# A change to a kernel

A Trainium2 kernel in Tile. Each change is traced through the code before it is run; then its result is given, and at the end why.

## The inputs

From the reference program:

~~~python
D_MODEL = 2048
BATCH = 1
SEQ = 512
DEPTH = 1
N_MIXERS = 4
N_SWA = (DEPTH + 3) // N_MIXERS
N_RWKV = (DEPTH + 2) // N_MIXERS
N_MLSTM = (DEPTH + 1) // N_MIXERS
N_FOX = DEPTH // N_MIXERS
SWA_HEAD_DIM = 64
SWA_HEADS = D_MODEL // SWA_HEAD_DIM
SWA_KV_HEADS = SWA_HEADS // 8
SWA_GROUP = SWA_HEADS // SWA_KV_HEADS
SWA_WIDTH = SWA_HEADS * SWA_HEAD_DIM
SWA_KV_WIDTH = SWA_KV_HEADS * SWA_HEAD_DIM
SWA_IN = 2 * SWA_WIDTH + 2 * SWA_KV_WIDTH
SWA_WINDOW = 128
SWA_BLOCK = 128
REL_BUCKETS = 32
REL_MAX_DIST = 128
RWKV_HEAD_DIM = 64
RWKV_HEADS = D_MODEL // RWKV_HEAD_DIM
RWKV_DECAY_LORA = 96
RWKV_AAA_LORA = 96
RWKV_N_MIX = 6
MLSTM_HEADS = 8
MLSTM_V_DIM = D_MODEL // MLSTM_HEADS
MLSTM_QK_DIM = MLSTM_V_DIM // 2
MLSTM_QK_WIDTH = MLSTM_HEADS * MLSTM_QK_DIM
MLSTM_V_WIDTH = MLSTM_HEADS * MLSTM_V_DIM
MLSTM_IN = 2 * MLSTM_QK_WIDTH + 3 * MLSTM_V_WIDTH + 2 * MLSTM_HEADS
MLSTM_CHUNK = 128
FOX_HEAD_DIM = 64
FOX_HEADS = D_MODEL // FOX_HEAD_DIM
FOX_BLOCK = 128
def setup_inputs(seed=0):
    out = dict(first_inputs(seed))
    for name, value in second_inputs(seed + 1).items():
        if name != "x":
            out[name + "_2"] = value
    return out
def setup_inputs(seed=0):
    import zlib
    import numpy as np
    out = dict(_drawn_inputs(seed))
    spreads = {}
    factors = {'swa_norm': 4.766,
     'swa_q_gain': 8.0,
     'swa_k_gain': 8.0,
     'swa_sinks': 8.0,
     'attn_norm_w_2': 4.489,
     'diff_subln_w_2': 7.967,
     'mla_q_norm_w_2': 8.0,
     'mla_kv_norm_w_2': 8.0,
     'final_norm_w_2': 2.865}
    for name, (base, spread) in spreads.items():
        noise = np.random.default_rng([zlib.crc32(name.encode()), seed]).standard_normal(out[name].shape)
        drawn = base * np.exp(spread * noise) if base else spread * noise
        out[name] = __import__('jax').numpy.asarray(drawn.astype(out[name].dtype))
    for name, factor in factors.items():
        out[name] = (out[name] * factor).astype(out[name].dtype)
    return out
~~~

## The kernel

This version passes the check below. Parts that the changes do not touch are left out, as marked.

~~~python
from contextlib import ExitStack
import math
import concourse.bass as bass
import concourse.tile as tile
from concourse import mybir
from concourse._compat import with_exitstack
from concourse.masks import make_identity
F32 = mybir.dt.float32
F32R = mybir.dt.float32r
ACTF = mybir.ActivationFunctionType
ALU = mybir.AluOpType
AX = mybir.AxisListType
PSUM = bass.MemoryType.PSUM
DRAM = bass.MemoryType.DRAM
D = 2048
KT = 16
S = 512
NTB = 4
META = 16
LK = S + META
HALF = LK // 2
# ... lines 22 to 25 left out
RATE_V, RATE_QK, RATE_G = 0.7, 0.55, 0.5
def f32(ap):
    return ap.bitcast(F32)
@with_exitstack
def mixer_kernel(ctx, tc, x, rel_bias, swa_norm, w_in1, q_gain, k_gain, sinks, w_out1,
# ... lines 31 to 33 left out
    class Pools:
        def __init__(self):
            self.open = {}
        def __call__(self, name, bufs=1, side=None, space=None):
# ... lines 38 to 42 left out
            else:
                kw["reuse_waits"] = "tile"
# ... lines 45 to 48 left out
        def close(self, *names):
            for n in names:
                self.open.pop(n).__exit__(None, None, None)
    NORM1 = nc.vector
    ctx.enter_context(tc.manual_schedule())
    P = Pools()
# ... lines 55 to 57 left out
    ps_pj = P("ps_pj", bufs=4, space=PSUM)
# ... lines 59 to 62 left out
        return ps_pj.tile([128, 512], F32, tag="pj", name="pj")
# ... lines 64 to 73 left out
    ot1_d = dram.tile([KT, 128, S], F32, name="ot1_d")
    ot2_d = dram.tile([KT, 128, S], F32, name="ot2_d")
# ... lines 76 to 78 left out
    def split(h, l, src, scale=None):
        kw = {} if scale is None else {"scale": scale}
        nc.scalar.activation(out=h, in_=src, func=ACTF.Copy, **kw)
        if scale is None:
            nc.vector.tensor_tensor(out=l, in0=src, in1=f32(h), op=ALU.subtract)
        else:
            nc.vector.scalar_tensor_tensor(
                out=l, in0=src, scalar=scale, in1=f32(h), op0=ALU.mult, op1=ALU.subtract)
    def rsqrt_mean(o, ss, n, rows=128):
        w = ss.shape[1]
        nc.gpsimd.tensor_scalar(out=o, in0=ss, scalar1=1.0 / n, scalar2=EPS,
                                op0=ALU.mult, op1=ALU.add)
        nc.gpsimd.tensor_tensor(out=o, in0=o, in1=mhalf[:rows, :w], op=ALU.pow)
    def mm(o, l, r, start, stop):
        nc.tensor.matmul(o, lhsT=l, rhs=r, start=start, stop=stop)
    class Weights:
        def __init__(self):
            self.raws = []
# ... lines 97 to 102 stand in the diff
            per = kper * ndma
            base = len(self.units)
            for r in range(0, nk, per):
                n = min(per, nk - r)
                self.raws.append((src, r, n, width))
# ... lines 108 to 111 left out
        def load(self, r):
            src, k0, n, width = self.raws[r]
            raw = wp.tile([128, 1024], F32, tag="raw", name="raw", bufs=RAWB)
            if len(src.shape) == 2:
                nc.sync.dma_start(
                    out=raw[:, :n * width].rearrange("p (k c) -> p k c", c=width),
                    in_=src[k0 * 128:(k0 + n) * 128, :].rearrange("(k p) c -> p k c", p=128))
            else:
                g = src.shape[1]
                for j in range(n):
                    nc.sync.dma_start(
# ... lines 123 to 143 stand in the diff
    RAWB, WB, LA = 3, 4, 2
    W = Weights()
# ... lines 146 to 182 stand in the diff
        o = [(k, b) for b in range(nb) for k in (0, 1)]
# ... lines 184 to 254 left out
    G1, G2, GQ, GKV, GSUB = 0, 16, 32, 36, 38
# ... lines 256 to 273 stand in the diff
    nc.vector.tensor_copy(out=identr, in_=ident)
# ... lines 275 to 277 left out
    ss1 = xs.tile([128, NTB, 4], F32, name="ss1")
    def squares(xcol, c, ss, pool, t):
        junk = pool.tile([128, 512], F32, tag="junk", name="junk", bufs=1)
# ... lines 281 to 295 left out
    bd = bm_d[0:1, 0:1]
# ... lines 297 to 312 left out
    def misc_b(srow, gq_t, gk_t, relt, hot, outm, lrow):
        nc.vector.tensor_scalar(out=nsink, in0=srow, scalar1=-1.0, scalar2=None, op0=ALU.mult)
        nc.vector.scalar_tensor_tensor(out=gkq, in0=gq_t, scalar=-0.125, in1=gk_t,
# ... lines 316 to 327 stand in the diff
            nc.vector.tensor_tensor(out=ljunk, in0=lrow[:, i * 128:i * 128 + 64],
                                    in1=lrow[:, i * 128 + 64:i * 128 + 128], op=ALU.mult)
            nc.vector.tensor_reduce(out=ldot[:, i:i + 1], in_=ljunk, axis=AX.X, op=ALU.add)
        nc.scalar.activation(out=ldot, in_=ldot, func=ACTF.Exp)
        nc.vector.tensor_tensor(out=nlam, in0=ldot[:, 1:2], in1=ldot[:, 0:1], op=ALU.subtract)
        nc.vector.tensor_scalar(out=nlam, in0=nlam, scalar1=-LAM0, scalar2=None, op0=ALU.add)
    for c in range(1, 3):
# ... lines 335 to 340 stand in the diff
            mi = misc_a()
        if k == 10:
            misc_b(*mi)
        wh, wl = W.get(c_kv, k)
        nx = k + 2
# ... lines 346 to 351 stand in the diff
            mm(kv_ps[b], ah, wh, k == 0, False)
            mm(kv_ps[b], ah, wl, False, False)
            mm(kv_ps[b], al, wh, False, k == KT - 1)
    ssr = xs.tile([128, NTB], F32, name="ssr")
    nc.vector.tensor_reduce(out=ssr, in_=ss1, axis=AX.X, op=ALU.add)
    rsqrt_mean(rstd1, ssr, D)
    P.close("xs")
    p1 = P("p1", side="right")
# ... lines 360 to 362 left out
    def hstat():
        return p1.tile([128, 8], F32, tag="st", name="st", bufs=4)
    def qn_t():
        return p1.tile([128, 512], F32, tag="qn", name="qn", bufs=3)
    def qs_t():
        return p1.tile([128, 8, 2, 64], F32R, tag="qs", name="qs", bufs=3)
# ... lines 369 to 377 left out
        sq = qn_t()
        nc.scalar.activation(out=sq[:, :256], in_=kn, func=ACTF.Square)
        st = hstat()
# ... lines 381 to 394 left out
        def tr(e, dst):
            tp = tpt()
            for g in range(4):
                nc.tensor.transpose(tp[:, g, :].bitcast(F32R),
                                    ks[:, e, g].rearrange("p a b -> p (a b)"), identr)
            if e == 0:
                nc.scalar.activation(out=dst[:, :, t * 128:(t + 1) * 128], in_=tp, func=ACTF.Copy)
            else:
                nc.vector.tensor_copy(out=dst[:, :, t * 128:(t + 1) * 128], in_=tp)
# ... lines 404 to 410 left out
    def swa_bias(g):
        for i in range(2):
            b = p1.tile([128, 4, 256], F32, tag="bias", name="bias", bufs=4)
            h0 = 8 * g + 4 * i
            nc.sync.dma_start(
                out=b,
                in_=bass.AP(tensor=bd.tensor, offset=bd.offset + h0 * 128 * 385 + 127,
                            ap=[[384, 128], [128 * 385, 4], [1, 256]]))
            biases[g, i] = b
    def swa_q(g):
        ps = [pj() for _ in range(NTB)]
# ... lines 422 to 433 stand in the diff
                                        op=ALU.mult)
                qs = qs_t()
                split(qs[:, :, 0, :], qs[:, :, 1, :], qn3)
                qt = p1.tile([128, 8, 128], F32R, tag="qt", name="qt", bufs=6)
                qts[g, t] = qt
                def tr(i):
                    tp = tpt()
                    for h in range(4):
                        nc.tensor.transpose(tp[:, h, :].bitcast(F32R),
                                            qs[:, 4 * i + h].rearrange("p a b -> p (a b)"), identr)
                    if i == 0:
                        nc.scalar.activation(out=qt[:, 0:4, :], in_=tp, func=ACTF.Copy)
# ... lines 446 to 454 stand in the diff
        items = [(g, t, i) for g in range(4) for t in range(NTB) for i in range(2)]
        st = {}
        def s1(n, j):
            g, t, i = items[n]
# ... lines 459 to 468 left out
            h0 = 8 * g + 4 * i
# ... lines 470 to 490 left out
        def norm(n):
            g, t, i = items[n]
            w = 128 if t == 0 else 256
            p, es, sm = st[n]["p"], st[n]["es"], st[n]["sm"]
            nc.vector.tensor_tensor(out=es, in0=es, in1=sm, op=ALU.add)
            nc.vector.reciprocal(out=es, in_=es)
            for b in range(4):
                NORM1.tensor_scalar(out=p[:, b, :w], in0=p[:, b, :w], scalar1=es[:, b:b + 1],
                                    scalar2=None, op0=ALU.mult)
        def s2(n, kb):
            g, t, i = items[n]
            if kb == 0:
                st[n]["pth"] = p1.tile([128, 2, 512], F32R, tag="pth", name="pth", bufs=1)
                st[n]["ptl"] = p1.tile([128, 2, 512], F32R, tag="ptl", name="ptl", bufs=1)
            tp = tpt()
            for b in range(4):
                nc.tensor.transpose(tp[:, b, :], st[n]["p"][:, b, kb * 128:(kb + 1) * 128], ident)
            split(st[n]["pth"][:, kb, :], st[n]["ptl"][:, kb, :], tp.rearrange("p a b -> p (a b)"))
        def s3(n):
            g, t, i = items[n]
            h0 = 8 * g + 4 * i
            nk = 1 if t == 0 else 2
            k0 = max(t - 1, 0)
            pth, ptl = st[n]["pth"], st[n]["ptl"]
            o = ps_pv.tile([128, 512], F32, tag="pv", name="pv")
            for kb in range(nk):
                v = vt[k0 + kb][:, g].rearrange("p a b -> p (a b)")
                mm(o, v, pth[:, kb, :], kb == 0, False)
                mm(o, v, ptl[:, kb, :], False, kb == nk - 1)
            tmp = p1.tile([64, 4, 128], F32, tag="otmp", name="otmp", bufs=1)
            nc.scalar.activation(out=tmp.rearrange("p a b -> p (a b)"), in_=o[64:128, :], func=ACTF.Copy)
# ... lines 522 to 574 stand in the diff
                og["gp"] = P("gp1", side="right")
                og["rb"] = og["gp"].tile([128, S], F32, name="rb1")
                for t in range(NTB):
                    row_bcast(og["rb"][:, t * 128:(t + 1) * 128], rstd1[:, t:t + 1])
            o = og["gp"].tile([128, S], F32, tag="oin", name="oin", bufs=2)
            k = 4 * c + m
            nc.sync.dma_start(out=o, in_=ot1_d[k])
            gate_evac(ps[m], og["rb"], o, 0.5, og["h"][:, k, :], og["l"][:, k, :], og["gp"])
        proj_t(c_g1[c], KT, [(slice(m * 128, (m + 1) * 128),
                              [(ps[m], lambda k: (xh1[:, k, :], xl1[:, k, :]))],
# ... lines 585 to 590 stand in the diff
    xl2 = xb.tile([128, KT, LK], F32R, tag="l", name="xl2")
    xr_p = P("xr", side="right")
    ss2 = xr_p.tile([128, NTB, 4], F32, name="ss2")
    def meta_in():
# ... lines 595 to 598 left out
        def rest():
            nc.scalar.activation(out=mjunk, in_=mt, func=ACTF.Square, accum_out=mss)
            rsqrt_mean(mrstd[:16], mss, D, rows=16)
            mps = ps_tp.tile([128, KT, 16], F32, tag="tp", name="mps")
            for k in range(KT):
                nc.tensor.transpose(mps[:, k, :], mt[:, k * 128:(k + 1) * 128], ident[:16, :16])
            mg = xr_p.tile([128, KT, 16], F32, name="mg")
            nc.vector.tensor_tensor(
                out=mg, in0=mps, in1=gcols[:, G2:G2 + 16].unsqueeze(2).to_broadcast([128, KT, 16]),
                op=ALU.mult)
            split(xh2[:, :, 0:16], xl2[:, :, 0:16], mg)
            row_bcast(rb2[:, 0:16], mrstd, 16)
# ... lines 611 to 643 left out
    B2 = {}
# ... lines 645 to 659 left out
        for nm_, shape, src in (
                ("relm", [128, LK], c_rel), ("mask", [128, LK], c_mask),
                ("cosq", [128, NTB, 32], c_cos[META:, :].rearrange("(t p) c -> p t c", p=128)),
                ("sinq", [128, NTB, 32], c_sin[META:, :].rearrange("(t p) c -> p t c", p=128)),
                ("cosm", [16, 32], c_cos[:META, :]), ("sinm", [16, 32], c_sin[:META, :])):
# ... lines 665 to 667 left out
        B2["rsub"] = p2c.tile([128, 32], F32, name="rsub")
        B2["p2c"] = p2c
        B2["lat"] = lat
    def small(name, n=4):
        return B2["p2c"].tile([128, n], F32, tag="sm_" + name, name=name, bufs=4)
# ... lines 673 to 691 left out
                def tr(k=k):
                    tp = tpt()
                    for t_ in range(NTB):
                        nc.tensor.transpose(tp[:, t_, :], cqn[:, t_, k * 128:(k + 1) * 128], ident)
                    split(B2["cqh"][:, k, :], B2["cql"][:, k, :], tp.rearrange("p a b -> p (a b)"),
                          gcols[:, GQ + k:GQ + k + 1])
# ... lines 698 to 713 left out
        s1 = kst[:n, b:b + 1]
# ... lines 715 to 719 left out
        rsqrt_mean(s1, s1, 256, rows=n)
# ... lines 721 to 750 left out
        src, dst = ((B2["krn"], B2["kph"]), (B2["krl"], B2["kpl"]))[e]
# ... lines 752 to 777 left out
            def tr(i=i):
                tp = tpt()
                for h in range(4):
                    nc.tensor.transpose(tp[:, h, :].bitcast(F32R),
                                        qs[:, 4 * i + h].rearrange("p a b -> p (a b)"), identr)
                dst = B2["qpt"][:, 4 * i:4 * i + 4, t * 128:(t + 1) * 128]
                if i == 0:
                    nc.scalar.activation(out=dst, in_=tp, func=ACTF.Copy)
                else:
                    nc.vector.tensor_copy(out=dst, in_=tp)
# ... lines 788 to 797 left out
    def ckx(k, c):
        c = slice(k * LK + c.start, k * LK + c.stop)
        return B2["ckh"][:, c], B2["ckl"][:, c]
# ... lines 801 to 806 stand in the diff
        kl = p2.tile([128, LK], F32R, tag="mkl", name="mkl", bufs=1)
# ... lines 808 to 813 left out
        def kev():
            for i in range(2):
                c = slice(i * HALF, (i + 1) * HALF)
# ... lines 817 to 822 stand in the diff
            for b0 in (0, 2, 4):
# ... lines 824 to 837 left out
                split(vh[:n, b0:b0 + nb].rearrange("p a b c -> p (a b c)"),
                      vl[:n, b0:b0 + nb].rearrange("p a b c -> p (a b c)"), pv[:n, :nb * 256])
        vh, vl = heads["v"]
        heads["m", h] = (qh, ql, kh, kl, vh[:, :, h % 2, :], vl[:, :, h % 2, :])
# ... lines 842 to 860 stand in the diff
                nc.vector.tensor_tensor(out=t[:, c], in0=pk[i][:, :HALF], in1=rb2[:, c], op=ALU.mult)
            split(kh, kl, t)
# ... lines 863 to 873 stand in the diff
            t = wide()
# ... lines 875 to 880 stand in the diff
                    nc.tensor.transpose(tp[:, b, :], t[:, b * 128:(b + 1) * 128], ident)
                split(vh[:, 0:4].rearrange("p a b -> p (a b)"), vl[:, 0:4].rearrange("p a b -> p (a b)"),
                      tp.rearrange("p a b -> p (a b)"))
            def tr2():
                tp = tpt()
                nc.tensor.transpose(tp[:16, 0, :], t[:, 512:528], ident)
                split(vh[:16, 4], vl[:16, 4], tp[:16, 0, :])
                F.done.add(("d", h))
# ... lines 889 to 895 stand in the diff
        order = [(kind, h) for h in range(8) for kind in "md"]
        items = [(kind, h, j) for kind, h in order for j in range(NTB)]
        st = {}
        def s1(n, comp):
            kind, h, j = items[n]
# ... lines 901 to 913 stand in the diff
            w = META + 128 * (j + 1)
            qs = slice(j * 128, (j + 1) * 128)
            parts = [(0, max(w, 256))] if j < 3 else [(0, HALF), (HALF, LK)]
            bias = B2["relm"] if diff else B2["mask"]
            p = p2.tile([128, LK], F32, tag="p", name="p2t", bufs=4)
            m = nm[:, comp:comp + 1]
            for pi, (a, b) in enumerate(parts):
# ... lines 921 to 935 left out
                nc.vector.tensor_tensor_reduce(
                    out=p[:, a:e], in0=sc[:, :e - a], in1=bias[:, b0 + a:b0 + e],
                    scale=2.0 ** -(h + 1) if diff else CSC, scalar=3e38 if pi == 0 else m,
                    op0=ALU.add, op1=ALU.min, accum_out=m)
# ... lines 940 to 945 stand in the diff
            sums, pt = st[n]["sums"], st[n]["p"]
            c = len(pt)
            nc.vector.reciprocal(out=sums[:, :c], in_=sums[:, :c])
            nc.vector.tensor_scalar(out=pt[0][:, :w], in0=pt[0][:, :w], scalar1=sums[:, 0:1],
                                    scalar2=None, op0=ALU.mult)
            if kind == "d":
                nc.vector.tensor_tensor(out=sums[:, 1:2], in0=sums[:, 1:2], in1=nlam, op=ALU.mult)
                nc.vector.scalar_tensor_tensor(out=pt[0][:, :w], in0=pt[1][:, :w], scalar=sums[:, 1:2],
# ... lines 954 to 959 stand in the diff
                z = slice(3 * ZROW + 256, 3 * ZROW + 384)
                nc.gpsimd.memset(f32(pth[:, z]), 0.0)
                nc.gpsimd.memset(f32(ptl[:, z]), 0.0)
            p = st[n]["p"][0]
# ... lines 964 to 970 left out
        def s2b(n):
            kind, h, j = items[n]
            hd = st[kind, h]
# ... lines 974 to 979 left out
        def s3(kind, h, part):
            hd = st[kind, h]
            pth, ptl, pbh, pbl = hd["pth"], hd["ptl"], hd["pbh"], hd["pbl"]
            vh, vl = heads[kind, h][4:]
            if part == 0:
                hd["o"] = ps_pv.tile([128, 512], F32, tag="pv", name="pv2")
# ... lines 986 to 994 left out
            for j in range(4):
                oc = o[:, j * 128 + 112:j * 128 + 128]
# ... lines 997 to 1018 stand in the diff
            cur = items[n] if n < N else None
# ... lines 1020 to 1044 stand in the diff
    F.feed(attn_pieces())
    F.rate = 0.0
# ... lines 1047 to 1056 stand in the diff
    def sub_rows():
        tp = tpt()
        nc.tensor.transpose(tp[:32, 0, :], B2["rsub"], ident)
# ... lines 1060 to 1062 left out
    def gate2(c):
        ps = [pj() for _ in range(4)]
        def evac(m):
# ... lines 1066 to 1082 left out
            if row < 8:
                r = gp.tile([128, S], F32, tag="rsb", name="rsb", bufs=3)
                src = rs_d[4 * row:4 * row + 4, :].rearrange("a b -> (a b)")
                nc.sync.dma_start(out=r, in_=src.partition_broadcast(128))
            gate_evac(ps[m], rb2[:, META:], o, G["sw"] if row < 8 else 0.5,
                      G["h"][:, k, :], G["l"][:, k, :], gp, r)
# ... lines 1089 to 1097 stand in the diff
    fb = fin.tile([128, D], F32, name="fb")
    ss3 = fin.tile([128, NTB, 4], F32, name="ss3")
    sr3 = fin.tile([128, NTB], F32, name="sr3")
    nc.sync.dma_start(out=fb, in_=fnorm.partition_broadcast(128))
    def out_ps(c, blocks, ch):
        cs = slice(c * 512, (c + 1) * 512)
        ps = [pj() for _ in blocks]
        def evac(i):
            t = blocks[i]
            nc.vector.tensor_tensor(out=hf[:, t, cs], in0=ps[i], in1=hf[:, t, cs], op=ALU.add)
            junk = fin.tile([128, 512], F32, tag="junk", name="junk", bufs=2)
            nc.scalar.activation(out=junk, in_=hf[:, t, cs], func=ACTF.Square,
# ... lines 1110 to 1127 stand in the diff
        for k, i in k_order(KT, len(blocks)):
            wh, wl = W.get(ch[k // 8], k % 8)
# ... lines 1130 to 1136 left out
    for c in range(4):
        cs = slice(c * 512, (c + 1) * 512)
        nc.sync.dma_start(out=hf[:, :, cs], in_=x1_d[:, cs].rearrange("(t p) c -> p t c", p=128))
    for c in range(3):
# ... lines 1141 to 1146 stand in the diff
    f = np.float32
    dist = np.arange(128)
# ... lines 1149 to 1166 left out
def kernel(**inputs):
# ... lines 1168 to 1175 left out
    for name, a in pairs:
        arrays[f"in_{name}_dram"] = a
        args.append(nc.dram_tensor(f"in_{name}_dram", a.shape, _mybir.dt.from_np(a.dtype), kind="ExternalInput").ap())
    args.append(nc.dram_tensor("out_0_dram", (1, 512, 2048), _mybir.dt.float32, kind="ExternalOutput").ap())
# ... lines 1180 to 1183 left out
~~~

## The check

Each version is built for the chip and then run in the instruction-level simulator with its race detector on. The run must end, and the outputs must be finite and agree with the reference within bounds. A version can fail by a data race, a semaphore race, a deadlock, NaN or inf, wrong values, a read of memory that it has not written, or a refusal by the build. The simulator fills memory that was never written with NaN and refuses most reads of bytes that still belong to an earlier tile. Tile gives a tile its slot at its first write; tiles of one tag take their slots in the order in which the code first writes them, while other ready work may be reordered; a deadlock over slots is found when the kernel is built.

## Change 1, to the kernel above

~~~diff
--- before.py
+++ after.py
@@ -97,6 +97,9 @@
             self.units = []
             self.nr = 0
             self.nu = 0
+            self.nl = 0
+            self.cur = -1
+            self.step = 0
             self.raw_t = {}
             self.hl = {}
         def chunk(self, src, nk, kper, width, ndma=2):
@@ -123,21 +126,38 @@
                         out=raw[:, j * width:(j + 1) * width].rearrange("p (g c) -> p g c", g=g),
                         in_=src[(k0 + j) * 128:(k0 + j + 1) * 128])
             self.raw_t[r] = raw
-        def ahead(self, u):
+        def high(self, u):
             while self.nu < len(self.units) and self.nu <= u:
                 r, o, n = self.units[self.nu]
                 while self.nr < len(self.raws) and self.nr <= r + RAWB - 2:
                     self.load(self.nr)
                     self.nr += 1
                 h = wp.tile([128, 512], F32R, tag="wh", name="wh", bufs=WB)
+                nc.scalar.activation(out=h[:, :n], in_=self.raw_t[r][:, o:o + n], func=ACTF.Copy)
+                self.hl[self.nu] = [h, None]
+                self.nu += 1
+        def low(self, u):
+            while self.nl < len(self.units) and self.nl <= u:
+                self.high(self.nl)
+                r, o, n = self.units[self.nl]
+                h = self.hl[self.nl][0]
                 l = wp.tile([128, 512], F32R, tag="wl", name="wl", bufs=WB)
-                split(h[:, :n], l[:, :n], self.raw_t[r][:, o:o + n])
-                self.hl[self.nu] = (h, l)
-                self.nu += 1
+                nc.vector.tensor_tensor(out=l[:, :n], in0=self.raw_t[r][:, o:o + n], in1=f32(h[:, :n]),
+                                        op=ALU.subtract)
+                self.hl[self.nl][1] = l
+                self.nl += 1
         def get(self, ch, k):
             base, kper, width = ch
             u = base + k // kper
-            self.ahead(u + LA)
+            if u == self.cur:
+                self.low(u + LA)
+                if self.step:
+                    self.high(u + LA + 1)
+                self.step += 1
+            else:
+                self.cur = u
+                self.step = 0
+                self.low(u + LA - 1)
             h, l = self.hl[u]
             o = (k % kper) * width
             return h[:, o:o + width], l[:, o:o + width]
@@ -146,37 +166,78 @@
     class Flow:
         def __init__(self):
             self.later = []
+            self.posts = []
+            self.pumped = 0
             self.extra = []
             self.done = set()
             self.credit = 0.0
             self.rate = 0.0
         def defer(self, n, fn):
             self.later.append([n, fn])
+        def post(self, fn):
+            self.posts.append(fn)
+        def run_posts(self):
+            while self.posts:
+                self.posts.pop(0)()
         def feed(self, pieces):
             self.extra.extend(pieces)
+        def run_due(self):
+            for d in self.later:
+                if d[0] <= 0:
+                    self.later.remove(d)
+                    self.run_posts()
+                    d[1]()
+                    return
         def unit(self):
+            self.run_posts()
             for d in self.later:
                 d[0] -= 1
-            if self.later and self.later[0][0] <= 0:
-                self.later.pop(0)[1]()
-            self.credit = min(self.credit + self.rate, 3.0)
+            self.run_due()
+            self.credit = min(self.credit + self.rate, 2.0)
             while self.credit >= 1.0 and self.extra:
-                need, fn = self.extra[0]
-                if need is not None and need not in self.done:
+                if self.extra[0][0] is not None and self.extra[0][0] not in self.done:
                     break
-                self.extra.pop(0)
-                fn()
+                self.pump()
                 self.credit -= 1.0
+        def plan(self, need, units):
+            n = 0
+            for nd, fn in self.extra:
+                if nd == need:
+                    break
+                n += 1
+            self.rate = n / units
+        def pump(self):
+            need, fn = self.extra.pop(0)
+            assert need is None or need in self.done, need
+            self.run_posts()
+            fn()
+        def require(self, tag):
+            while tag not in self.done:
+                self.pump()
+                self.pumped += 1
         def flush_later(self):
             while self.later:
-                self.later.pop(0)[1]()
+                d = min(self.later, key=lambda d: d[0])
+                self.later.remove(d)
+                self.run_posts()
+                d[1]()
+            self.run_posts()
         def flush(self):
             self.flush_later()
             while self.extra:
-                need, fn = self.extra.pop(0)
-                assert need is None or need in self.done, need
-                fn()
+                self.pump()
+            self.flush_later()
     F = Flow()
+    def split(h, l, src, scale=None, src_l=None):
+        kw = {} if scale is None else {"scale": scale}
+        nc.scalar.activation(out=h, in_=src, func=ACTF.Copy, **kw)
+        def low():
+            if scale is None:
+                nc.vector.tensor_tensor(out=l, in0=src, in1=f32(h), op=ALU.subtract)
+            else:
+                nc.vector.scalar_tensor_tensor(
+                    out=l, in0=src, scalar=scale, in1=f32(h), op0=ALU.mult, op1=ALU.subtract)
+        F.post(low)
     def k_order(nk, nb):
         if nk < 6:
             return [(k, b) for k in range(nk) for b in range(nb)]
@@ -256,18 +317,24 @@
     xa = P("xa", side="left")
     xh1 = xa.tile([128, KT, S], F32R, tag="h", name="xh1")
     xl1 = xa.tile([128, KT, S], F32R, tag="l", name="xl1")
+    bvp = P("bvp", side="right")
+    bvec = bvp.tile([32, 384], F32, name="bvec")
     xs = P("xs", side="right")
-    def load_x(c):
+    def load_x(c, parts=1):
         t = xs.tile([128, NTB, 512], F32, tag="x", name="xcol", bufs=3)
-        nc.sync.dma_start(out=t, in_=x[:, c * 512:(c + 1) * 512].rearrange("(t p) c -> p t c", p=128))
+        n = 512 // parts
+        for i in range(parts):
+            o = c * 512 + i * n
+            nc.sync.dma_start(out=t[:, :, i * n:(i + 1) * n],
+                              in_=x[:, o:o + n].rearrange("(t p) c -> p t c", p=128))
         return t
-    xc = [load_x(0)]
-    W.load(0)
-    W.nr = 1
     grow = xs.tile([39, 128], F32, name="grow")
     for r, ap in ((0, swa_norm), (16, attn_norm), (32, qnorm), (36, kvnorm), (38, subln)):
         n = ap.shape[1] // 128
         nc.scalar.dma_start(out=grow[r:r + n, :], in_=ap[0].rearrange("(k p) -> k p", p=128))
+    xc = [load_x(0, 2)]
+    W.load(0)
+    W.nr = 1
     make_identity(nc, ident)
     nc.vector.memset(mhalf, -0.5)
     nc.vector.memset(ones2, 1.0)
@@ -316,12 +383,13 @@
                                        op0=ALU.mult, op1=ALU.mult)
         bps = ps_sc.tile([128, 512], F32, tag="sc", name="bps")
         nc.tensor.matmul(bps[:32, :384], lhsT=relt, rhs=hot, start=True, stop=True)
-        bvec = xs.tile([32, 384], F32, name="bvec")
         nc.vector.scalar_tensor_tensor(out=bvec, in0=bps[:32, :384], scalar=-1.0, in1=outm,
                                        op0=ALU.mult, op1=ALU.add)
-        nc.sync.dma_start(
-            out=bass.AP(tensor=bd.tensor, offset=bd.offset, ap=[[128 * 385, 32], [385, 128], [1, 383]]),
-            in_=bvec[:, 0:383].unsqueeze(1).to_broadcast([32, 128, 383]))
+        for g in range(4):
+            nc.sync.dma_start(
+                out=bass.AP(tensor=bd.tensor, offset=bd.offset + g * 8 * 128 * 385,
+                            ap=[[128 * 385, 8], [385, 128], [1, 383]]),
+                in_=bvec[8 * g:8 * g + 8, 0:383].unsqueeze(1).to_broadcast([8, 128, 383]))
         ljunk = xs.tile([128, 64], F32, name="ljunk")
         ldot = xs.tile([128, 2], F32, name="ldot")
         for i in range(2):
@@ -335,6 +403,7 @@
         xc.append(load_x(c))
     x_to_t(xc[0], 0, 0, xh1, xl1, 0, G1)
     x_to_t(xc[0], 0, 1, xh1, xl1, 0, G1, True)
+    F.run_posts()
     for k in range(KT):
         if k == 2:
             xc.append(load_x(3))
@@ -346,6 +415,7 @@
         if nx < KT:
             x_to_t(xc[nx // 4], nx // 4, nx % 4, xh1, xl1, 0, G1, nx % 2 == 1)
         squares(xc[k // 4], k // 4, ss1, xs, k % 4)
+        F.run_posts()
         for b in range(NTB):
             ah = xh1[:, k, b * 128:(b + 1) * 128]
             al = xl1[:, k, b * 128:(b + 1) * 128]
@@ -422,12 +492,13 @@
         def evac(t):
             qn = qn_t()
             nc.scalar.activation(out=qn, in_=ps[t], func=ACTF.Copy, scale=rstd1[:, t:t + 1])
-            sq = p1.tile([128, 512], F32, tag="sq", name="sq", bufs=1)
+            sq = p1.tile([128, 512], F32, tag="sq", name="sq", bufs=2)
             nc.scalar.activation(out=sq, in_=qn, func=ACTF.Square)
             st = hstat()
-            nc.vector.tensor_reduce(out=st, in_=sq.rearrange("p (h d) -> p h d", h=8),
-                                    axis=AX.X, op=ALU.add)
-            rsqrt_mean(st, st, 64)
+            def stat():
+                nc.vector.tensor_reduce(out=st, in_=sq.rearrange("p (h d) -> p h d", h=8),
+                                        axis=AX.X, op=ALU.add)
+                rsqrt_mean(st, st, 64)
             def norm():
                 qn3 = qn.rearrange("p (h d) -> p h d", h=8)
                 nc.vector.tensor_tensor(out=qn3, in0=qn3, in1=st.unsqueeze(2).to_broadcast([128, 8, 64]),
@@ -446,9 +517,10 @@
                     else:
                         nc.vector.tensor_copy(out=qt[:, 4:8, :], in_=tp)
                         F.done.add(("q", g, t))
-                F.defer(4, lambda: tr(0))
-                F.defer(5, lambda: tr(1))
-            F.defer(4, norm)
+                F.defer(3, lambda: tr(0))
+                F.defer(4, lambda: tr(1))
+            F.defer(2, stat)
+            F.defer(6, norm)
         proj_n(c_q[g], KT, lambda k, b: (xh1[:, k, b * 128:(b + 1) * 128],
                                          xl1[:, k, b * 128:(b + 1) * 128]), ps, evac)
     def swa_pieces():
@@ -522,53 +594,59 @@
             ot = p1.tile([128, 2, 128], F32, tag="ot", name="ot", bufs=2)
             o4 = o.rearrange("p (k a c) -> p k a c", k=2, a=2)
             t4 = tmp.rearrange("p (k a) c -> p k a c", a=2)
-            for a in range(2):
-                nc.vector.tensor_tensor(out=ot[64 * a:64 * a + 64], in0=o4[0:64, :, a, :],
-                                        in1=t4[:, :, a, :], op=ALU.add)
-            kt0 = h0 // 2
-            nc.sync.dma_start(
-                out=ot1_d[kt0:kt0 + 2, :, t * 128:(t + 1) * 128].rearrange("k p c -> p k c"), in_=ot)
+            def fin():
+                for a in range(2):
+                    nc.vector.tensor_tensor(out=ot[64 * a:64 * a + 64], in0=o4[0:64, :, a, :],
+                                            in1=t4[:, :, a, :], op=ALU.add)
+                kt0 = h0 // 2
+                F.defer(2, lambda: nc.sync.dma_start(
+                    out=ot1_d[kt0:kt0 + 2, :, t * 128:(t + 1) * 128].rearrange("k p c -> p k c"), in_=ot))
+            F.post(fin)
             del st[n]
         out_p = []
         N = len(items)
         for n in range(N + 2):
             cur = n < N
-            if cur:
-                need = ("q", items[n][0], items[n][1])
-                out_p.append((need, lambda n=n: s1(n, 0)))
+            need = ("q", items[n][0], items[n][1]) if cur else None
+            prev = 1 <= n <= N
+            def first(n=n, cur=cur, prev=prev):
+                if cur:
+                    s1(n, 0)
+                if prev:
+                    norm(n - 1)
+            out_p.append((need, first))
             if n >= 2:
                 out_p.append((None, lambda n=n: s3(n - 2)))
-            if 1 <= n <= N:
-                out_p.append((None, lambda n=n: s2(n - 1, 0)))
             if cur:
                 out_p.append((None, lambda n=n: s1(n, 1)))
-            if 1 <= n <= N and items[n - 1][1] > 0:
+            if prev:
+                out_p.append((None, lambda n=n: s2(n - 1, 0)))
+            if prev and items[n - 1][1] > 0:
                 out_p.append((None, lambda n=n: s2(n - 1, 1)))
-            if cur:
-                need, last = out_p.pop()
-                out_p.append((need, lambda f=last, n=n: (f(), norm(n))))
         return out_p
     F.feed(swa_pieces())
     F.rate = 0.66
     for g in range(4):
         swa_q(g)
     def gate_evac(ps, rb, o, c, h, l, pool, r=None):
-        gs = pool.tile([128, 512], F32, tag="gs", name="gs", bufs=2)
+        gs = pool.tile([128, 512], F32, tag="gs", name="gs", bufs=4)
         th = pool.tile([128, 512], F32, tag="th", name="th", bufs=2)
         nc.vector.tensor_tensor(out=gs, in0=ps, in1=rb, op=ALU.mult)
-        if r is not None:
-            nc.vector.tensor_tensor(out=o, in0=o, in1=r, op=ALU.mult)
         nc.scalar.activation(out=th, in_=gs, func=ACTF.Tanh, scale=0.5)
-        nc.vector.scalar_tensor_tensor(out=gs, in0=th, scalar=1.0, in1=gs, op0=ALU.add, op1=ALU.mult)
-        nc.vector.scalar_tensor_tensor(out=gs, in0=o, scalar=c, in1=gs, op0=ALU.mult, op1=ALU.mult)
-        split(h, l, gs)
+        def rest():
+            if r is not None:
+                nc.vector.tensor_tensor(out=o, in0=o, in1=r, op=ALU.mult)
+            nc.vector.scalar_tensor_tensor(out=gs, in0=th, scalar=1.0, in1=gs, op0=ALU.add, op1=ALU.mult)
+            nc.vector.scalar_tensor_tensor(out=gs, in0=o, scalar=c, in1=gs, op0=ALU.mult, op1=ALU.mult)
+            F.defer(1, lambda: split(h, l, gs))
+        F.defer(2, rest)
     og = {}
     def gate1(c):
         ps = [pj() for _ in range(4)]
         def evac(m):
             if c == 0 and m == 0:
                 F.flush()
-                P.close("p1")
+                P.close("p1", "bvp")
                 og["p"] = P("og1", side="right")
                 og["h"] = og["p"].tile([128, KT, S], F32R, name="ogh1")
                 og["l"] = og["p"].tile([128, KT, S], F32R, name="ogl1")
@@ -585,6 +663,7 @@
                               lambda m=m: evac(m)) for m in range(4)])
     for c in range(4):
         gate1(c)
+    F.flush_later()
     P.close("gp1", "xa")
     xb = P("xb", side="left")
     xh2 = xb.tile([128, KT, LK], F32R, tag="h", name="xh2")
@@ -801,6 +880,8 @@
     heads = {}
     def mla_proj(h):
         p2 = B2["p2"]
+        if h:
+            F.require(("s1", "m", h - 1))
         qh = p2.tile([128, S], F32R, tag="mqh", name="mqh", bufs=1)
         ql = p2.tile([128, S], F32R, tag="mql", name="mql", bufs=1)
         kh = p2.tile([128, LK], F32R, tag="mkh", name="mkh", bufs=1)
@@ -817,6 +898,8 @@
                 split(kh[:, c], kl[:, c], pk[i][:, :HALF], -1.0)
         proj_t(ckv, 2, [(slice(0, 128), [(pk[i][:, :HALF], hv[i]) for i in range(2)], kev)])
         if h % 2 == 0:
+            if h:
+                F.require(("s3", "m", h - 1))
             vh = p2.tile([128, 5, 2, 128], F32R, tag="mvh", name="mvh", bufs=1)
             vl = p2.tile([128, 5, 2, 128], F32R, tag="mvl", name="mvl", bufs=1)
             heads["v"] = (vh, vl)
@@ -842,19 +925,23 @@
         F.done.add(("m", h))
     def diff_qk(h):
         p2 = B2["p2"]
-        qh = p2.tile([128, S], F32R, tag="dqh", name="dqh", bufs=1)
-        ql = p2.tile([128, S], F32R, tag="dql", name="dql", bufs=1)
-        kh = p2.tile([128, LK], F32R, tag="dkh", name="dkh", bufs=1)
-        kl = p2.tile([128, LK], F32R, tag="dkl", name="dkl", bufs=1)
+        tiles = []
         pq = pj()
         pk = [pj(), pj()]
         hv = halves(xk)
         def qev():
+            if h:
+                F.require(("s1", "d", h - 1))
+            for nm_, n in (("dqh", S), ("dql", S), ("dkh", LK), ("dkl", LK)):
+                tiles.append(p2.tile([128, n], F32R, tag=nm_, name=nm_, bufs=1))
+            heads["d", h] = tuple(tiles)
+            qh, ql = tiles[:2]
             t = wide()
             nc.vector.scalar_tensor_tensor(out=t[:, :S], in0=pq, scalar=-0.125 * 2.0 ** (h + 1),
                                            in1=rb2[:, META:], op0=ALU.mult, op1=ALU.mult)
             split(qh, ql, t[:, :S])
         def kev():
+            kh, kl = tiles[2:]
             t = wide()
             for i in range(2):
                 c = slice(i * HALF, (i + 1) * HALF)
@@ -863,11 +950,8 @@
         proj_t(c_dqk[h], KT, [
             (slice(0, 128), [(pq, lambda k: xk(k, slice(META, LK)))], qev),
             (slice(128, 256), [(pk[i][:, :HALF], hv[i]) for i in range(2)], kev)])
-        heads["d", h] = (qh, ql, kh, kl)
     def diff_v(h):
         p2 = B2["p2"]
-        vh = p2.tile([128, 5, 128], F32R, tag="dvh", name="dvh", bufs=1)
-        vl = p2.tile([128, 5, 128], F32R, tag="dvl", name="dvl", bufs=1)
         pk = [pj(), pj()]
         hv = halves(xk)
         def ev():
@@ -875,6 +959,11 @@
             for i in range(2):
                 c = slice(i * HALF, (i + 1) * HALF)
                 nc.vector.tensor_tensor(out=t[:, c], in0=pk[i][:, :HALF], in1=rb2[:, c], op=ALU.mult)
+            if h:
+                F.require(("s3", "d", h - 1))
+            vh = p2.tile([128, 5, 128], F32R, tag="dvh", name="dvh", bufs=1)
+            vl = p2.tile([128, 5, 128], F32R, tag="dvl", name="dvl", bufs=1)
+            heads["d", h] += (vh, vl)
             def tr():
                 tp = tpt()
                 for b in range(4):
@@ -889,7 +978,6 @@
             F.defer(2, tr)
             F.defer(3, tr2)
         proj_t(c_dv[h], KT, [(slice(0, 128), [(pk[i][:, :HALF], hv[i]) for i in range(2)], ev)])
-        heads["d", h] += (vh, vl)
     CSC = 192 ** -0.5
     PTW = ZROW * 3 + S
     def attn_pieces():
@@ -901,13 +989,6 @@
             p2 = B2["p2"]
             diff = kind == "d"
             qh, ql, kh, kl, vh, vl = heads[kind, h]
-            if j == 0 and comp == 0:
-                hd = dict(
-                    pth=p2.tile([128, PTW], F32R, tag="pth", name="pth2", bufs=1),
-                    ptl=p2.tile([128, PTW], F32R, tag="ptl", name="ptl2", bufs=1),
-                    pbh=p2.tile([16, 4, 16], F32R, tag="pbh", name="pbh", bufs=1),
-                    pbl=p2.tile([16, 4, 16], F32R, tag="pbl", name="pbl", bufs=1))
-                st[kind, h] = hd
             if comp == 0:
                 st[n] = dict(sums=small("sums", 2), nm=small("nm", 2), p=[])
             sums, nm = st[n]["sums"], st[n]["nm"]
@@ -940,6 +1021,8 @@
             nc.scalar.activation(out=p[:, :w], in_=p[:, :w], func=ACTF.Exp, scale=-1.0, bias=m,
                                  accum_out=sums[:, comp:comp + 1])
             st[n]["p"].append(p)
+            if j == 3 and comp == (1 if diff else 0):
+                F.done.add(("s1", kind, h))
         def norm(n):
             kind, h, j = items[n]
             w = META + 128 * (j + 1)
@@ -954,6 +1037,13 @@
                                                in1=pt[0][:, :w], op0=ALU.mult, op1=ALU.add)
         def s2(n):
             kind, h, j = items[n]
+            if j == 0:
+                p2 = B2["p2"]
+                st[kind, h] = dict(
+                    pth=p2.tile([128, PTW], F32R, tag="pth", name="pth2", bufs=1),
+                    ptl=p2.tile([128, PTW], F32R, tag="ptl", name="ptl2", bufs=1),
+                    pbh=p2.tile([16, 4, 16], F32R, tag="pbh", name="pbh", bufs=1),
+                    pbl=p2.tile([16, 4, 16], F32R, tag="pbl", name="pbl", bufs=1))
             hd = st[kind, h]
             pth, ptl = hd["pth"], hd["ptl"]
             if j == 0:
@@ -997,22 +1087,25 @@
                 mm(oc, vh[:16, j + 1, :], pbh[:, j, :], False, False)
                 mm(oc, vh[:16, j + 1, :], pbl[:, j, :], False, False)
                 mm(oc, vl[:16, j + 1, :], pbh[:, j, :], False, j == 3)
+            F.done.add(("s3", kind, h))
             ot = B2["p2"].tile([128, S], F32, tag="ot", name="ot2", bufs=1)
             nc.scalar.activation(out=ot, in_=o, func=ACTF.Copy)
             if kind == "d":
                 sq = B2["p2"].tile([128, LK], F32, tag="p", name="sq2", bufs=4)
                 nc.scalar.activation(out=sq[:, :S], in_=ot, func=ACTF.Square)
                 hd["sq"] = sq
-            nc.sync.dma_start(out=ot2_d[h + (8 if kind == "m" else 0)], in_=ot)
+            F.defer(3, lambda: nc.sync.dma_start(out=ot2_d[h + (8 if kind == "m" else 0)], in_=ot))
         def s4(h):
             sq = st["d", h]["sq"]
             sp = ps_sc.tile([128, 512], F32, tag="sc", name="sqs")
             for j in range(4):
                 nc.tensor.matmul(sp[:, 2 * j:2 * j + 2], lhsT=sq[:, j * 128:(j + 1) * 128], rhs=ones2,
                                  start=True, stop=True)
-            ssq = small("ssq")
-            nc.vector.tensor_copy(out=ssq, in_=sp[:, 0:8].rearrange("p (a b) -> p a b", b=2)[:, :, 0])
-            rsqrt_mean(B2["rsub"][:, 4 * h:4 * h + 4], ssq, 128)
+            def fin():
+                ssq = small("ssq")
+                nc.vector.tensor_copy(out=ssq, in_=sp[:, 0:8].rearrange("p (a b) -> p a b", b=2)[:, :, 0])
+                rsqrt_mean(B2["rsub"][:, 4 * h:4 * h + 4], ssq, 128)
+            F.post(fin)
         out_p = []
         N = len(items)
         for n in range(N + 3):
@@ -1020,25 +1113,24 @@
             prev = items[n - 1] if 1 <= n <= N else None
             old = items[n - 2] if 2 <= n <= N + 1 else None
             older = items[n - 3] if n >= 3 else None
-            if cur:
-                out_p.append(((cur[0], cur[1]), lambda n=n: s1(n, 0)))
-            if old and old[2] == 3:
+            def first(n=n, cur=cur, prev=prev):
+                if cur:
+                    s1(n, 0)
+                if prev:
+                    norm(n - 1)
+            out_p.append(((cur[0], cur[1]) if cur else None, first))
+            hend = old and old[2] == 3
+            if hend:
                 out_p.append((None, lambda o=old: s3(o[0], o[1], 0)))
-            if prev and not (old and old[2] == 3):
-                out_p.append((None, lambda n=n: s2(n - 1)))
             if cur and cur[0] == "d":
                 out_p.append((None, lambda n=n: s1(n, 1)))
-            if old and old[2] == 3:
+            if hend:
                 out_p.append((None, lambda o=old: s3(o[0], o[1], 1)))
-                if prev:
-                    out_p.append((None, lambda n=n: s2(n - 1)))
             if prev:
+                out_p.append((None, lambda n=n: s2(n - 1)))
                 out_p.append((None, lambda n=n: s2b(n - 1)))
             if older and older[2] == 3 and older[0] == "d":
                 out_p.append((None, lambda o=older: s4(o[1])))
-            if cur:
-                need, last = out_p.pop()
-                out_p.append((need, lambda f=last, n=n: (f(), norm(n))))
         return out_p
     F.flush_later()
     open_p2()
@@ -1047,10 +1139,10 @@
     mla_proj(0)
     diff_qk(0)
     for h in range(8):
-        F.rate = RATE_V
+        F.plan(("d", h), 15)
         diff_v(h)
         if h < 7:
-            F.rate = RATE_QK
+            F.plan(("m", h + 1), 34 + 4 + 2 + 3 * (h % 2))
             mla_proj(h + 1)
             diff_qk(h + 1)
     G = {}
@@ -1089,9 +1181,10 @@
         proj_t(c_g2[c], KT, [(slice(m * 128, (m + 1) * 128),
                               [(ps[m], lambda k: xk(k, slice(META, LK)))],
                               lambda m=m: evac(m)) for m in range(4)])
-    F.rate = RATE_G
+    F.plan(None if False else ('end',), 60)
     for c in range(4):
         gate2(c)
+    F.flush_later()
     P.close("gp2", "xb")
     fin = P("fin", side="left")
     hf = fin.tile([128, NTB, D], F32, name="hf")
@@ -1110,18 +1203,21 @@
                                  accum_out=ss3[:, t, c:c + 1])
             nc.vector.tensor_tensor(out=hf[:, t, cs], in0=hf[:, t, cs], in1=fb[:, cs], op=ALU.mult)
             if c == 3:
-                s1 = sr3[:, t:t + 1]
-                nc.vector.tensor_reduce(out=s1, in_=ss3[:, t, :], axis=AX.X, op=ALU.add)
-                rsqrt_mean(s1, s1, D)
-                for q in range(4):
-                    d = hf[:, t, q * 512:(q + 1) * 512]
-                    if q % 2:
-                        nc.scalar.activation(out=d, in_=d, func=ACTF.Copy, scale=s1)
-                    else:
-                        nc.vector.tensor_scalar(out=d, in0=d, scalar1=s1, scalar2=None, op0=ALU.mult)
-                    if q % 2:
-                        nc.sync.dma_start(out=out[t * 128:(t + 1) * 128, (q - 1) * 512:(q + 1) * 512],
-                                          in_=hf[:, t, (q - 1) * 512:(q + 1) * 512])
+                F.post(lambda: last(t, junk))
+        def last(t, junk):
+            s1 = sr3[:, t:t + 1]
+            nc.vector.tensor_reduce(out=s1, in_=ss3[:, t, :], axis=AX.X, op=ALU.add)
+            rsqrt_mean(s1, s1, D)
+            F.defer(2, lambda: scale(t, s1))
+        def scale(t, s1):
+            for q in range(4):
+                d = hf[:, t, q * 512:(q + 1) * 512]
+                if q % 2:
+                    nc.scalar.activation(out=d, in_=d, func=ACTF.Copy, scale=s1)
+                    nc.sync.dma_start(out=out[t * 128:(t + 1) * 128, (q - 1) * 512:(q + 1) * 512],
+                                      in_=hf[:, t, (q - 1) * 512:(q + 1) * 512])
+                else:
+                    nc.vector.tensor_scalar(out=d, in0=d, scalar1=s1, scalar2=None, op0=ALU.mult)
         def lhs(k, i):
             c_ = slice(blocks[i] * 128, (blocks[i] + 1) * 128)
             return G["h"][:, k, c_], G["l"][:, k, c_]
@@ -1141,6 +1237,8 @@
         out_ps(c, [0, 1, 2, 3], c_o2[c])
     out_ps(3, [0, 1, 2], c_o2[3])
     out_ps(3, [3], c_o2b)
+    F.flush_later()
+    print("pumped", F.pumped)
     P.close("fin", "og2", "ps_pv", "ps_tp", "ps_sc", "ps_pj", "w", "const", "dram")
 def _constants():
     import numpy as np
~~~

### Trace

1. Hunks in order.
 - `Weights`: `ahead` becomes `high` and `low`; tags `raw` (3), `wh` and `wl` (4 each).
 - `Flow`: `posts`, `run_due`, `pump`, `plan`, `require`; credit cap 3 to 2; a second `split` posts its subtract.
 - `bvec` moves to pool `bvp`; `load_x` takes parts; `grow` loads come earlier.
 - The write to `bd` becomes four DMAs.
 - `F.run_posts()` is added around the first loop.
 - `swa_q`: `sq` bufs 2, `stat` deferred 2, `norm` 6, `tr` 3 and 4.
 - SWA pieces reordered; `fin` posted, its DMA deferred.
 - `gate_evac`: `gs` bufs 4, the tail deferred; `bvp` closed with `p1`.
 - MLA/diff: `require` before bufs=1 tiles; allocations moved.
 - Attention pieces reordered; `pth2` allocated in `s2`; `ot` DMA deferred; `s4` posts.
 - `plan` replaces rates; the final scale is posted, then deferred; `flush_later` is added before closes.

2. Weights. Can a live `wh` slot be taken? With 512-wide units, a first visit to u does `low(u+1)`. The second does `low(u+2)`, the third `high(u+3)`. At k=2, units 2..5 fill four slots, and unit 1's matmuls are already issued. The old LA=2 with WB=4 limits the interleaved tail to two k values. In it, 14 and 15 alternate and never repeat a unit, so the top is `low(16)`, while 13 had called `high(16)`. Units 13..16 make four, and 13 is finished. For `raw`, `high` leads `low` by at most one unit and loads r+1, evicting r-2, which both have passed. This closes.

3. The posted low half: can a reader precede it? In the first loop `F.run_posts()` stands before the matmuls, and x_to_t(k+2) runs in trip k, so each `xl1` block is written two trips early. Trips 0 and 1 are covered by the call before the loop. Trip 15 posts nothing new from `x_to_t`. Elsewhere `run_due` and `pump` both call `self.run_posts()` before the function, so `s3` after `s2` sees `ptl`, and `tr` after `norm` sees `qs`. `gate1` ends in `F.flush_later()`, which drains `ogl1`. These close.

4. `bvec`. Four DMAs cover heads 8g..8g+7, disjoint. `swa_bias` reads heads 8g+4i..+3, whose farthest in-head offset is 127+127·384+255 = 49150. Row 127 begins at 48895, so column 255 is read, inside the 383 written. `bvec` now outlives `xs`, and `bvp` closes after the flush. The extra 1.5 KiB and the second `sq` (2 KiB) are small; the totals cannot be formed from the printed lines.

5. `swa_q` timing. Evacs come two units apart, at 0, 2, 4, 6. `stat0` is due at 2, `stat1` at 4, `norm0` at 6. `sq` slot 0 is rewritten at evac2 (4) and slot 1 at evac3 (6): both reduced already. One due item runs per unit, so can a deferred output DMA push `norm0` past 6? Once it is due, only items appended before it run ahead of it, namely `stat0` and DMAs due by unit 2, so by unit 6 it is first.

6. `qn` has three buffers, so evac3 takes qn0's slot. `norm0` issues its multiply and the scalar high copy in unit 6, before evac3, but the posted low, which reads qn0, may be emitted in unit 7. Is that a cycle? ScalarE at evac3 waits for VectorE's low. That low needs only the scalar copy queued before evac3 and vector work that uses earlier evacs. Nothing ahead of it needs evac3, so work on VectorE can proceed and the wait ends. The margin is thin: one more unit of delay would put the high copy behind evac3 on ScalarE.

7. The K path also uses `qn_t()` for `sq`. Whether its four t blocks run through `F.defer`, with posts between, is in left-out lines and is not judged.

8. SWA order. Trip n emits s1(n,0), norm(n-1), s3(n-2), s1(n,1), s2(n-1,·). `pth`, with one buffer, is first written in s2(n-1) after s3(n-2). At the end, s3(31) is the last piece and its `fin` is posted, and `fin` defers a DMA. Does `flush_later` lose it? Only with `later` empty on entry. About 44 pieces follow the q(3,0) gate, and about 51 units at 0.66 consume some 36. So s3(30) falls inside `flush`; its DMA is in `later`, the loop runs, posts fin31, then issues its DMA. It closes, through that timing.

9. `gate_evac`. `rest` is due 2 units after evac and the split 1 later. `th` and `oin` (2 buffers) are needed again at evac m+2, four units on; `gs` has 4. The post of the split is drained by the next unit or by `flush_later` before `gp1` and `gp2` close.

10. `require`. mla_proj(1) pumps up to s1 of m0; the gate ("m",0) is already done. The even-h `mvh` needs s3 of m(h-1), which passes s1 of d(h-1). ("d",h-1) is set by `tr2`, three units after diff_v(h-1); `mla_proj` runs its earlier projections first, by the plan's own 4+2 units. diff_v(h) pumps past m h, done already. The assertion holds on these counts. Whether `wide()` shares tag `p`, held across the `require` in `ev`, is in a left-out line.

11. Attention order. `pth2` in `s2` at j=0 follows s3 part 1 of the previous head in the same trip. Tag `p`: trip n of kind d holds two of n-1 and two of n, four slots. `sq2` appears when two m items hold one each, and for the last head when no item holds one. `hd` is used first in `s2`. It closes.

12. The last output block. evac(3) posts `last`, which defers `scale`. If no `F.unit()` followed the evac, `flush_later` would find `later` empty, run `last` and leave `scale` unissued. The order is in left-out lines. The count in `F.plan(("d", h), 15)` for a 16-step projection fits an evac that precedes the sixteenth unit. In that order the unit runs `last` and `flush_later` runs `scale`. In `scale`, q=0 is issued before the DMA at q=1. `t` is evac's own local, so the lambda binds the right row.

13. PSUM. Posted lows read `ps` after the next chunk's `pj()` may be issued; TensorE then waits on VectorE, whose queue does not need that matmul. Reads and writes of a bank stay ordered, within one tile by Tile's same-bank dependencies and, where the next tile takes the slot, through the tile release. The Trainium skill's rule on bank collision is kept by that ordering. New VectorE operands such as `o4[0:64]` with `t4` are unchanged in placement.

14. Weighing. No certain fault follows from the printed lines. The riskiest new access is the posted low on qn0 against evac3's reuse of the slot, closed by `F.defer(6, norm)` landing in unit 6. Next are the final `scale`, resting on evac before unit, and slot cycles in unseen K-path or `wide` lines. The forecast is a pass, with a slot deadlock as the main alternative.

Verdict before the run: it passes the check (chance of passing: 62 in 100).

### Result

The version passed the check.

## Why change 1 passed

A near version deadlocked:

~~~text
DeadlockException: Deadlock detected!
Tile pth2_9050 (needed by I-9054, InstMemset from kernel.py::1029) is waiting for a slot of tag 'pth' of pool 'p2' (bufs=1); all of that tag's slots are held by pth2_8659.
Tile raw_9059 (needed by I-9060, InstDMACopy from kernel.py::125) is waiting for a slot of tag 'raw' (without tag= or offset=, a tile's tag is its name) of pool 'w' (bufs=3); all of that tag's slots are held by raw_8730, raw_8858, raw_8986.
Tile mvh_8906 (needed by I-8925, InstActivation from kernel.py::222) is waiting for a slot of tag 'mvh' (without tag= or offset=, a tile's tag is its name) of pool 'p2' (bufs=1); all of that tag's slots are held by mvh_7653.
[cut]
~~~

From that version to this one (the hunks that bear on the fault; 11 others are left out):

~~~diff
--- before.py
+++ after.py
@@ -195,11 +196,24 @@
             self.credit = min(self.credit + self.rate, 2.0)
             while self.credit >= 1.0 and self.extra:
-                need, fn = self.extra[0]
-                if need is not None and need not in self.done:
+                if self.extra[0][0] is not None and self.extra[0][0] not in self.done:
                     break
-                self.extra.pop(0)
-                self.run_posts()
-                fn()
+                self.pump()
                 self.credit -= 1.0
+        def plan(self, need, units):
+            n = 0
+            for nd, fn in self.extra:
+                if nd == need:
+                    break
+                n += 1
+            self.rate = n / units
+        def pump(self):
+            need, fn = self.extra.pop(0)
+            assert need is None or need in self.done, need
+            self.run_posts()
+            fn()
+        def require(self, tag):
+            while tag not in self.done:
+                self.pump()
+                self.pumped += 1
         def flush_later(self):
             while self.later:
@@ -886,4 +899,6 @@
         proj_t(ckv, 2, [(slice(0, 128), [(pk[i][:, :HALF], hv[i]) for i in range(2)], kev)])
         if h % 2 == 0:
+            if h:
+                F.require(("s3", "m", h - 1))
             vh = p2.tile([128, 5, 2, 128], F32R, tag="mvh", name="mvh", bufs=1)
             vl = p2.tile([128, 5, 2, 128], F32R, tag="mvl", name="mvl", bufs=1)
@@ -1002,4 +1022,6 @@
                                  accum_out=sums[:, comp:comp + 1])
             st[n]["p"].append(p)
+            if j == 3 and comp == (1 if diff else 0):
+                F.done.add(("s1", kind, h))
         def norm(n):
             kind, h, j = items[n]
@@ -1066,4 +1088,5 @@
                 mm(oc, vh[:16, j + 1, :], pbl[:, j, :], False, False)
                 mm(oc, vl[:16, j + 1, :], pbh[:, j, :], False, j == 3)
+            F.done.add(("s3", kind, h))
             ot = B2["p2"].tile([128, S], F32, tag="ot", name="ot2", bufs=1)
             nc.scalar.activation(out=ot, in_=o, func=ACTF.Copy)
~~~

The easiest break is single-slot attention tiles. At even h, `mla_proj` writes a new `mvh` whose only slot holds the V rows that `s3` of head h-1 still has to read. If those `s3` pieces are emitted after the write, the ScalarE copy waits for the slot, while `s2` and `s3` need later work behind that copy.

`F.require(("s3", "m", h - 1))`, before `vh = p2.tile(`, keeps this right. `pump` emits pieces in order until `s3` runs `F.done.add(("s3", kind, h))`, so the old tile's readers come first. The gates met on the way, up to ("d", h-1), are already set, so its assertion holds.

The near version lacked that line, and its `Flow` had neither `require` nor `plan`. Its message shows `mvh_8906`, needed by the activation I-8925, waiting on `mvh_7653`. `pth2_9050`, needed by I-9054, waiting on `pth2_8659`, and `raw_9059`, waiting on three raw tiles, are likely knock-on waits. The message is cut, so the full cycle is not shown.

The deciding rule comes from the task's stated Tile rules and the message: a slot is given at first write, and a tag's order is code order; with `tc.manual_schedule()`, as here, each engine also issues its instructions in the order written, so work behind the waiting copy cannot pass it. The kernel before the change also had no such guard; it passed the check, likely because its older piece order and rates kept the pieces ahead (that reason was not tested).

On a chip. No chip run of this version is shown, and a pass in the simulator leaves that open.

The trace in hindsight. The forecast was right. Step 10 is the deciding one: it recounts the gates that the pumping passes, and its "even-h `mvh` needs s3 of m(h-1)" names the line that matters. Step 14 ranked the `qn0` reuse above it, though it kept a slot deadlock as the main alternative.

Step 8's 44 pieces recount: 5+4+4+25+4+2.

Steps 2, 5, 6, 7, 8, 9, 10 and 12 lean on left-out lines or guessed pacing: the rest of `k_order`, the evac spacing, the K path, `wide()` and the order of the last unit. The pass settles for this build that the final `scale` is issued and that neither the `qn0` reuse nor `wide()` deadlocks.

To carry over. When a change reorders or repaces pieces that read single-buffer tiles, check for each new write that the old tile's last reader is emitted earlier by a tested condition rather than by a rate, and that every gate passed on the way is already set.
